# A change to a kernel

A Trainium2 kernel in raw Bass. Each change is traced through the code before it is run; then its result is given, and at the end why.

## The inputs

From the reference program:

~~~python
D_MODEL = 1024
BATCH = 1
SEQ = 256
DEPTH = 1
GRID_W = 64
CTX_LEN = 256
MLA_HEADS = 8
MLA_NOPE = 64
MLA_ROPE = 32
MLA_QK = MLA_NOPE + MLA_ROPE
MLA_V = 64
Q_LORA = 384
KV_LORA = 256
NA_HEADS = 8
NA_DIM = 64
NA_WIN_H = 8
NA_WIN_W = 16
MIX_WIDTH = MLA_HEADS * MLA_V + NA_HEADS * NA_DIM
Q_COLS = Q_LORA + NA_HEADS * NA_DIM
KV_COLS = KV_LORA + MLA_ROPE + 2 * NA_HEADS * NA_DIM
N_GROUPS = 4
EXPERTS_PER_GROUP = 4
N_EXPERTS = N_GROUPS * EXPERTS_PER_GROUP
TOP_K_IN_GROUP = 2
D_EXPERT = 512
Q_BLOCK = 128
ROPE_THETA = 10000.0
NORM_EPS = 1e-6
MASK_VALUE = -1e30
CHUNK = 64
D_MIX = D_MODEL
HEAD_DIM = 64
N_HEADS_A = 8
N_HEADS_B = 8
D_A = N_HEADS_A * HEAD_DIM
D_B = N_HEADS_B * HEAD_DIM
SG_BLOCK = 128
D_FF = 2816
CONV_W = 3
EPS = 1e-6
D_IN = 2 * D_A + 3 * D_B + N_HEADS_B
_drawn_inputs = setup_inputs
def setup_inputs(seed=0):
    out = dict(first_inputs(seed))
    for name, value in second_inputs(seed + 1).items():
        if name != "x":
            out[name + "_2"] = value
    return out
def setup_inputs(seed=0):
    import zlib
    import numpy as np
    out = dict(_drawn_inputs(seed))
    spreads = {}
    factors = {'b_mod': 2.728,
     'norm_attn_g': 8.0,
     'norm_ffn_g': 4.956,
     'q_a_norm_g': 8.0,
     'kv_a_norm_g': 8.0,
     'na_rel_bias': 4.467,
     'b_router_group': 8.0,
     'b_router_expert': 8.0,
     'norm_mix_g_2': 3.508,
     'sg_ln_g_2': 7.938,
     'norm_ffn_g_2': 11.191,
     'b_conv_2': 22.955,
     'norm_final_g_2': 21.554,
     'sg_b_2': 3.254}
    for name, (base, spread) in spreads.items():
        noise = np.random.default_rng([zlib.crc32(name.encode()), seed]).standard_normal(out[name].shape)
        drawn = base * np.exp(spread * noise) if base else spread * noise
        out[name] = __import__('jax').numpy.asarray(drawn.astype(out[name].dtype))
    for name, factor in factors.items():
        out[name] = (out[name] * factor).astype(out[name].dtype)
    return out
~~~

## The kernel

This version passes the check below. Parts that the changes do not touch are left out, as marked.

~~~python
from contextlib import ExitStack
import concourse.bass as bass
from concourse import mybir
P = 128
T = 256
D = 1024
KD = D // P
NT = T // P
H = 8
HD = 64
QK = 96
NOPE, ROPE = 64, 32
QL, KVL = 384, 256
GRID_W = 64
NE, NG, EG = 16, 4, 4
# ... lines 16 to 18 left out
EPS = 1e-6
BIG = 1e30
# ... lines 21 to 24 left out
AX = mybir.AxisListType.X
SLOTS = 6
SLOT = 4096
CAP = 64
NPAIR = NE // 2
N_MOD = 12
L_QL, L_MOD, L_NAQ, L_KVL, L_NAK, L_NAV, L_UQ, L_UKV = 0, 1, 5, 6, 7, 8, 9, 10
# ... lines 32 to 53 left out
    before = [m for m in range(n) if slot_of(m) == slot_of(n)]
    return before[-1] if before else None
def landed_count(n):
    first = L_IN2 if n >= L_IN2 else 0
    return 16 * sum(1 for m in range(first, n + 1) if slot_of(m) == slot_of(n))
def columns(widths):
    at, out = 0, {}
# ... lines 61 to 64 left out
VEC, NVEC = columns([("c", 16), ("b_mod", 48), ("g_attn", 8), ("g_ffn", 8), ("g_qa", 3), ("g_kva", 2),
                     ("g_final", 8), ("g_mix2", 8), ("g_ffn2", 8), ("b_conv", 44), ("w_conv", 132),
# ... lines 67 to 73 stand in the diff
PROD = ([("ql", i, "AD"[i % 2]) for i in range(3)] + [("naq", i, "AD"[i % 2]) for i in range(4)]
        + [("kvl", 0, "D"), ("kvl", 1, "A"), ("kr", 0, "D")]
        + [("nak", i, "AD"[i % 2]) for i in range(4)] + [("krs", 0, "D"), ("rotk", 0, "D")]
# ... lines 77 to 81 left out
W_IN = {"ql": (0, QL), "naq": (QL, 512), "kvl": (QL + 512, 288), "nak": (QL + 800, 512), "nav": (QL + 1312, 512)}
# ... lines 83 to 92 left out
def chunks(prod, loads, narrow):
    out = []
    for n, (kind, i, _e) in enumerate(prod):
        if kind in narrow:
            first, cols = narrow[kind]
# ... lines 98 to 102 left out
CHUNK1 = chunks(PROD, {"ql": L_QL, "kvl": L_KVL, "naq": L_NAQ, "nak": L_NAK, "nav": L_NAV},
# ... lines 104 to 106 left out
OUT1, OUT2 = len(CHUNK1), len(CHUNK2)
# ... lines 108 to 129 left out
def block_pair_kernel(nc, xT_d, ctxT_d, vec_d, row_d, con_d, w_mod, w_in, w_uq, w_ukv, bias_d, w_out,
                      wr_d, w_gate, w_up, w_down, w_in2, wf_d, sgw_d, w_out2, w_up2, w_down2, gfin_d, out_d):
    with ExitStack() as ctx:
        def sb(name, shape):
            return ctx.enter_context(nc.sbuf_tensor(name, shape, F32))
        def sem(name):
            return ctx.enter_context(nc.semaphore(name))
        banks = [ctx.enter_context(nc.psum_tensor(f"banks{i}", [P, 2, 512], F32)) for i in range(4)]
        bank = [banks[i // 2][:, i % 2, :] for i in range(8)]
        with ExitStack() as first:
            def sb_first(name, shape):
                return first.enter_context(nc.sbuf_tensor(name, shape, F32))
# ... lines 142 to 146 left out
        with ExitStack() as early:
            def sb_early(name, shape):
                return early.enter_context(nc.sbuf_tensor(name, shape, F32R))
# ... lines 150 to 159 left out
            h2tok_hi = sb_early("h2tok_hi", [P, NT, D])
        def sb_r(name, shape):
            return ctx.enter_context(nc.sbuf_tensor(name, shape, F32R))
# ... lines 163 to 170 left out
        xT = sb("xT", [P, KD, T])
        att = sb("att", [P, 4, 512])
        con = sb("con", [P, CON_ROPE])
# ... lines 174 to 176 left out
        rs = sb("rs", [P, 8])
# ... lines 178 to 187 left out
        small = sb("small", [P, 16, 32])
        posm = sb("posm", [P, 2 * NE])
        turns_f = sb("turns_f", [P, 3])
# ... lines 191 to 193 left out
        rstd, rope, lat = front[:, 0:512], front[:, 512:512 + NROPE], front[:, 512 + NROPE:512 + NROPE + 1792]
# ... lines 195 to 200 left out
        outtok = ring[:, 2, 0:2048].rearrange("p (q n) -> p q n", n=D)
        g_row = arena[:, 7168:8192]
        kT = arena[:, 0:4096].rearrange("p (h t) -> p h t", t=2 * T)
        bias = arena[:, 0:4096].rearrange("p (h q n) -> p h q n", q=NT, n=T)
# ... lines 205 to 210 stand in the diff
        pick_w = arena[:, 5120:5376].rearrange("p (q e s) -> p q e s", q=NT, s=CAP)
        xs = att[:, :, :].rearrange("p a (k s) -> p (a k) s", s=4 * CAP)
        hid = lat[:, 640:1152]
        hidT = lat[:, 1280:1792].rearrange("p (f s) -> p f s", s=2 * CAP)
# ... lines 215 to 242 left out
        ident = con[:, CON["ident"]:CON["ident"] + P]
# ... lines 244 to 247 left out
        namask = con[:, CON["namask"]:CON["namask"] + 64]
        same, turn, rot = (rope[:, CON[name] - CON_ROPE:CON[name] - CON_ROPE + P] for name in ("same", "turn", "rot"))
        cos, sin = (rope[:, CON[name] - CON_ROPE:CON[name] - CON_ROPE + T] for name in ("cos", "sin"))
        iota = con[:, CON["iota"]:CON["iota"] + CAP]
        pick20 = con[:, CON["pick20"]:CON["pick20"] + 20]
# ... lines 253 to 259 stand in the diff
        def chunk_src(chunk, c):
# ... lines 261 to 286 left out
        used = sem("used")
# ... lines 288 to 298 left out
        var = sem("var")
# ... lines 300 to 311 left out
        ATT = [{n: sem(f"{n}{i}") for n in ("scores", "maxed", "exped", "scaled", "turned", "pt", "pv", "out")}
               for i in range(2)]
        bias_ready = sem("bias_ready")
        proj_out, resid = sem("proj_out"), sem("resid")
        logits_part, logits_copied = sem("logits_part"), sem("logits_copied")
        wr_scaled, tok_sq, tok_inv = sem("wr_scaled"), sem("tok_sq"), sem("tok_inv")
# ... lines 318 to 323 stand in the diff
        silu_g, hid_made, hid_t, hidT_done = sem("silu_g"), sem("hid_made"), sem("hid_t"), sem("hidT_done")
        y_hi, y_lo, scattered = sem("y_hi"), sem("y_lo"), sem("scattered")
        scattered_bank, resid_m = sem("scattered_bank"), sem("resid_m")
# ... lines 327 to 360 left out
            return wide_lo, 4 * (n - L_UP + 1)
# ... lines 362 to 367 stand in the diff
            return bank[4 + m // 2][:, (m % 2) * T:(m % 2 + 1) * T]
# ... lines 369 to 380 left out
        KVL_FIRST = [p[:2] for p in PROD].index(("kvl", 0))
        UQ_FIRST = [p[:2] for p in PROD].index(("ur", 0))
        @block.sync
        def _(sp):
# ... lines 385 to 390 left out
            def w_in_part(name):
                first, width = W_IN[name]
# ... lines 393 to 416 left out
            def expert_load(i, j, done=None):
                stage, half, e = j // 4, j // 2 % 2, j % 2
                n = L_MOE + 2 * stage + e
                cols = slice(half * SLOT // 2, (half + 1) * SLOT // 2)
                dst, landed_at = ring[:, slot_of(n), cols], (landed, landed_later)[half][slot_of(n)]
                if done is not None:
                    dst, landed_at = done
                sp.dma_start(dst, (w_gate, w_up, w_down)[stage][i * 2 + e][:, cols]).then_inc(landed_at, 16)
# ... lines 425 to 429 left out
            def expert_loads(i, freed, js):
                for j in js:
                    sp.wait_ge(used, freed + (j + 1))
                    expert_load(i, j)
# ... lines 434 to 439 left out
            def spare_loads(i, freed):
                for j in range(8, 12):
                    sp.wait_ge(used, freed + (j + 1))
# ... lines 443 to 449 left out
            def odd_down_tiles(i, freed):
                for e in range(2):
                    expert_tile(i, 2, e, freed)
            def rest_of_window(done):
                expert_loads(1, done, (1, 3, 4, 5, 6, 7))
                expert_tile(2, 0, 0)
                spare_loads(2, done)
                shared_tiles(2, done + 12)
                gate_loads(3)
                odd_down_tiles(3, done + 12)
                shared_tiles(3, done + 24)
# ... lines 461 to 579 left out
        def _(act):
            steps = [0]
            def link(ins):
                steps[0] += 1
                ins.then_inc(astep, 1)
                act.wait_ge(astep, steps[0])
# ... lines 586 to 726 left out
            def norm(r, updated, beside, after):
                prefetch(ACT.Sqrt)
                for k in range(KD):
                    beside(k)
                    act.wait_ge(updated, k + 1)
                    nc.scalar.activation(sq[:, k, :], xT[:, k, :], ACT.Square).then_inc(squared, 1)
                after()
                act.wait_ge(var, NORM_STEP[r] + 1)
                nc.scalar.activation(rs[:, 0:2], rs[:, 0:2], ACT.Sqrt).then_inc(std, 1)
            prefetch(ACT.Sqrt)
# ... lines 737 to 760 stand in the diff
            act.wait_ge(turns_ready, 1)
            windows = act.value_load(turns_i[0:1, 0:1], min_val=1, max_val=T // CAP)
            with act.Fori(0, windows) as w:
                def inputs(count, b, k0):
                    act.wait_ge(gathered, count)
                    for k in range(2):
                        nc.scalar.activation(xs[:, k0 + k, :], bank[b][:, k * T:(k + 1) * T], ACT.Identity,
                                             bias=mod[:, 24 + k0 + k, 0:1], scale=A2[:, k0 + k:k0 + k + 1]).then_inc(xs_a, 1)
                def expert_pair(d, odd, gathers):
                    act.wait_ge(used, w * 96 + d * 24 + (12 * odd + 4))
# ... lines 771 to 774 left out
                    act.wait_ge(used, w * 96 + d * 24 + (12 * odd + 10))
                    act.wait_ge(scattered, w * 8 + d * 2 + (odd + 2))
                    nc.scalar.activation(ysb_hi[:, 0:512], bank[2][:, :], ACT.Identity, scale=slot_w[:, odd:odd + 1]
                                         ).then_inc(y_hi, 1)
                    if gathers:
                        inputs(w * 16 + d * 4 + 7, 0, 4)
                    act.wait_ge(used, w * 96 + d * 24 + (12 * odd + 12))
                    nc.scalar.activation(ysb_hi[:, 512:1024], bank[3][:, :], ACT.Identity, scale=slot_w[:, odd:odd + 1]
                                         ).then_inc(y_hi, 1)
                inputs(w * 16 + 1, 0, 0)
                inputs(w * 16 + 3, 2, 4)
                with act.Fori(0, NPAIR // 2 - 1) as d:
                    expert_pair(d, 0, False)
                    expert_pair(d, 1, True)
                expert_pair(NPAIR // 2 - 1, 0, False)
                expert_pair(NPAIR // 2 - 1, 1, False)
            prefetch(ACT.Sqrt)
            act.wait_ge(used, windows * 96)
            for k in range(KD):
                act.wait_ge(resid_m, k + 1)
                nc.scalar.activation(sq[:, k, :], xT[:, k, :], ACT.Square).then_inc(squared, 1)
            chunk_to_hi(1, CHUNK2, 0)
            act.wait_ge(var, NORM_STEP[2] + 1)
            nc.scalar.activation(rs[:, 0:4], rs[:, 0:4], ACT.Sqrt).then_inc(std, 1)
            for k in range(KD):
                act.wait_ge(normed, NORMED[2] + k + 1)
                nc.scalar.activation(h2_hi[:, k, :], h2[:, k, :], ACT.Copy).then_inc(h2_hi_done, 1)
                if k % 2 == 0 and k < 6:
                    chunk_to_hi(1, CHUNK2, 1 + k // 2)
            def out_of_psum2(n):
# ... lines 805 to 807 left out
                if kind == "u":
                    ins = nc.scalar.activation(ug[:, i, :], src[:, :], ACT.Gelu)
                elif kind == "va":
                    ins = nc.scalar.activation(vg[:, i, :], src[:, :], ACT.Gelu)
                elif kind == "nck":
                    ins = nc.scalar.activation(nck[:, 2 * i:2 * i + 2, :].rearrange("p a t -> p (a t)"), src[:, :],
                                               ACT.Copy, scale=-1.0)
                elif kind == "v":
                    ins = nc.scalar.activation(v2[:, i, :], src[:, :], ACT.Copy)
                elif kind == "q":
                    ins = nc.scalar.activation(q2[:, i, :], src[:, 0:T], ACT.Copy, scale=HD ** -0.5)
                elif kind == "k":
                    ins = nc.scalar.activation(k2[:, i, :], src[:, 0:T], ACT.Copy)
# ... lines 821 to 931 left out
        def _(pe):
# ... lines 933 to 1023 left out
            def clear(b):
                return nc.tensor.matmul(bank[b][:, :], zero.broadcast_to([P, P]), zero.broadcast_to([P, 512]),
                                        start=True, stop=False, skip_group_check=True)
            def stay_awake(n, b):
                for _ in range(n):
                    clear(b)
# ... lines 1030 to 1119 left out
            def values(units, A, i):
# ... lines 1121 to 1146 left out
            def pair_scores(s):
# ... lines 1148 to 1150 left out
                for e in range(2):
                    if a == 0:
                        lhs, rhs = qT[:, 2 * hp + e, q * P:(q + 1) * P], kT[:, 2 * hp + e, :]
                    else:
                        rows = slice(HD * e, HD * (e + 1))
# ... lines 1156 to 1184 left out
            def out_part(stage, chunk, c, m, ks):
                high, low = chunk_part(w_hi, chunk, c + m), chunk_part(w_lo, chunk, c + m)
                dst = bank[OUT_BANK[stage][m]][:, 0:T]
                for k in ks:
                    nc.tensor.matmul(dst, high[:, k, :], mix_hi[stage][:, k, :], start=(k == 0), stop=False)
                    nc.tensor.matmul(dst, low[:, k, :], mix_hi[stage][:, k, :], start=False, stop=False)
                    last = nc.tensor.matmul(dst, high[:, k, :], mix_lo[stage][:, k, :], start=False, stop=(k == KD - 1))
                return last
# ... lines 1193 to 1199 left out
            def turn_x(k):
# ... lines 1201 to 1209 stand in the diff
                return nc.tensor.matmul(bank[3][g:g + 32, cols], weights[:, k, :], moving, start=(k < 4), stop=(k >= 4),
                                        skip_group_check=True)
            def early_out(m, ks):
                out_split(0, OUT1, m)
# ... lines 1214 to 1236 left out
            pe.wait_ge(A["out"], 8)
# ... lines 1238 to 1261 stand in the diff
                order = (2, 3, 0, 1) if r == 2 else (0, 1)
# ... lines 1263 to 1284 left out
            nc.tensor.matmul(bank[3][:, 352:372], logit_parts[:, T:T + 1].broadcast_to([P, P]), pick20,
# ... lines 1286 to 1292 stand in the diff
            nc.tensor.matmul(bank[3][:, 384:400], upper_b, first_q, start=True, stop=True)
            nc.tensor.matmul(bank[3][:, 400:416], ones_b, first_q, start=True, stop=False)
# ... lines 1295 to 1303 stand in the diff
            def scatter(odd, ms, final=False):
                for m in ms:
# ... lines 1306 to 1308 left out
                    if final and m % 2 == 1 and m < KD - 1:
                        last.then_inc(scattered_bank, 1)
                if ms[-1] == KD - 1:
                    last.then_inc(scattered, 1)
            with pe.Fori(0, windows) as w:
                def gather(d, b, ks, parts):
                    for part in parts:
                        for k in ks:
                            dst = bank[b + (k - ks[0]) // 2][:, k % 2 * T:(k % 2 + 1) * T]
                            for q in range(NT):
                                last = nc.tensor.matmul(dst, part[:, q, k * P:(k + 1) * P],
                                                        picks_r[:, q * T:(q + 1) * T],
                                                        start=(part is h2tok_hi and q == 0 and k % 2 == 0),
                                                        stop=(part is h2tok_lo and q == NT - 1), skip_group_check=True)
                            if part is h2tok_lo and k % 2 == 1:
                                last.then_inc(gathered, 1)
# ... lines 1325 to 1340 left out
                def gate_or_up(n, k, odd):
                    if n == L_MOE and odd:
# ... lines 1343 to 1355 stand in the diff
                                at = CAP * (2 * odd + e)
                                last = nc.tensor.matmul(bank[2 + j][CAP * e:CAP * (e + 1), :],
                                                        xs[:, k, at:at + CAP], gate_or_up(n + e, k, odd),
                                                        start=(k == 0), stop=(k == KD - 1))
                                if k % 4 == 3:
                                    last.then_inc(used, 1)
                    if not first:
                        scatter(1 - odd, range(4))
                    pe.wait_ge(hid_made, w * 8 + d * 2 + (odd + 1))
                    for f in range(4):
                        last = nc.tensor.transpose(bank[2][:, f * P:(f + 1) * P], hid[:, f * P:(f + 1) * P], ident)
# ... lines 1367 to 1378 left out
                    for half in range(2):
# ... lines 1380 to 1386 left out
                        for f in range(4):
                            for e in range(2):
# ... lines 1389 to 1395 left out
                                if f == 3:
                                    last.then_inc(used, 1)
                        if gathers and half == 0:
                            pe.wait_ge(xs_a, w * 16 + d * 4 + 6)
                            pe.wait_ge(xs_d, w * 16 + d * 4 + 6)
                            gather(d + 1, 0, range(4, KD), (h2tok_hi, h2tok_lo))
                pe.wait_ge(picked_t, w * 4 + 1)
# ... lines 1403 to 1410 stand in the diff
                    expert_pair(d + 1, 0, False)
# ... lines 1412 to 1448 left out
            def product2(kind, i, parts=None):
# ... lines 1450 to 1453 left out
                done = True
# ... lines 1455 to 1459 left out
                elif kind in STRIPS2:
                    parts = range(4) if parts is None else parts
                    done = 3 in parts
# ... lines 1463 to 1465 left out
                elif kind in ("q", "k"):
                    parts = range(3) if parts is None else parts
                    done = 2 in parts
# ... lines 1469 to 1484 left out
            def spread_rows():
# ... lines 1486 to 1488 left out
                for j in range(2):
                    for i in range(4):
                        rows = slice(32 * i, 32 * i + H)
# ... lines 1492 to 1675 left out
        def _(dve):
            steps = [0]
            def link(ins):
                steps[0] += 1
                ins.then_inc(vstep, 1)
                dve.wait_ge(vstep, steps[0])
            V = nc.vector
            def bc(ap, axis, shape):
                return ap.unsqueeze(axis).broadcast_to(shape)
            def low_part(dst, src, high):
                return V.tensor_tensor(dst, src, high.bitcast(F32), ALU.subtract)
# ... lines 1687 to 1870 left out
            def scale(units, A, s):
# ... lines 1872 to 1877 left out
            def outputs(units, A, i):
# ... lines 1879 to 1883 left out
                low_part(mix_lo[1][:, k, :], src, high).then_inc(A["out"], 1)
# ... lines 1885 to 1893 left out
            cq = small[:, 3, 0:16]
            dve.wait_ge(in_row, 32)
# ... lines 1896 to 1907 stand in the diff
                dve.wait_ge(sumsq, SUMMED[r] + 2)
                link(V.tensor_scalar(rs[:, 0:2], bank[NORM_BANK[r]][:, 0:2], 1.0 / D, EPS, ALU.mult, ALU.add))
                V.reciprocal(rs[:, 0:2], rs[:, 0:2]).then_inc(var, 1)
                dve.wait_ge(spread, 3)
                for k in range(KD):
                    V.scalar_tensor_tensor(dst[:, k, :], xT[:, k, :], gain(k), bank[NORM_BANK[r]][:, T:2 * T],
# ... lines 1914 to 1961 stand in the diff
            def pick_first():
# ... lines 1963 to 1982 stand in the diff
                weights = small[:, :, :].rearrange("p a b -> p (a b)")
                def inputs(count, b, k0):
                    dve.wait_ge(gathered, count)
                    for k in range(2):
                        V.tensor_scalar(xs[:, k0 + k, :], bank[b][:, k * T:(k + 1) * T], A2[:, k0 + k:k0 + k + 1],
                                        mod[:, 24 + k0 + k, 0:1], ALU.mult, ALU.add).then_inc(xs_d, 1)
                def result_low(d, odd, half):
                    at = slice(512 * half, 512 * (half + 1))
                    dve.wait_ge(y_hi, w * 16 + d * 4 + (2 * odd + half + 1))
                    V.scalar_tensor_tensor(ysb_lo[:, at], bank[2 + half][:, :], slot_w[:, odd:odd + 1],
                                           ysb_hi[:, at].bitcast(F32), ALU.mult, ALU.subtract).then_inc(y_lo, 1)
# ... lines 1994 to 1999 stand in the diff
                                              .rearrange("p (e s) -> p e s", e=2),
                                              bc(weights[:, bass.ds(d * 4 + (2 * odd + 15 * 32 + NE * q), 2)], 2,
                                                 [P, 2, CAP]), ALU.mult)
                    ins.then_inc(picked, 1)
                    if gathers:
                        dve.wait_ge(picked, w * 8 + d * 2 + 2)
                        for q in range(NT):
                            ins = V.tensor_tensor(pick_t[:, q], bc(iota, 1, [P, 4, CAP]),
                                                  bc(posm[:, bass.ds(d * 4 + (NE * q + 4), 4)], 2, [P, 4, CAP]), ALU.is_equal)
                        ins.then_inc(picked_t, 1)
                    if last:
                        V.tensor_scalar(posm[:, :], posm[:, :], -float(CAP), None, ALU.add).then_inc(posm_moved, 1)
# ... lines 2012 to 2015 left out
                    dve.wait_ge(used, w * 96 + d * 24 + (12 * odd + 8))
# ... lines 2017 to 2021 left out
                    V.tensor_scalar(place[:, odd, :], bank[3][:, 0:T], 0.0, None, ALU.is_gt).then_inc(place_done, 1)
                    if gathers:
                        inputs(w * 16 + d * 4 + 6, 1, 2)
                    dve.wait_ge(place_done, w * 8 + d * 2 + (odd + 1))
                    result_low(d, odd, 0)
# ... lines 2027 to 2034 stand in the diff
                expert_pair(NPAIR // 2 - 1, 0, False)
                expert_pair(NPAIR // 2 - 1, 1, False, last=True)
            for m in range(KD):
                if m == KD - 2:
                    dve.wait_ge(scattered, windows * 8 + 2)
                elif m % 2 == 0:
                    dve.wait_ge(scattered_bank, windows * 3 + m // 2)
# ... lines 2042 to 2212 left out
def kernel(**inputs):
# ... lines 2214 to 2232 left out
    con = _np.zeros((P, NCON), _np.float32)
# ... lines 2234 to 2244 left out
    half = ROPE // 2
    inv = (_np.float32(10000.0) ** (-_np.arange(0, half, 2, dtype=_np.float32) / _np.float32(half))).astype(_np.float32)
    pos = _np.arange(T)
    ang = _np.concatenate([(pos // GRID_W).astype(_np.float32)[:, None] * inv,
# ... lines 2249 to 2255 stand in the diff
    con[:, CON["pick20"]:CON["pick20"] + 20] = i % 32 == _np.arange(20)
    q, k = _np.arange(T), _np.arange(T)
# ... lines 2258 to 2296 left out
~~~

## The check

Each version is built for the chip and then run in the instruction-level simulator with its race detector on. The run must end, and the outputs must be finite and agree with the reference within bounds. A version can fail by a data race, a semaphore race, a deadlock, NaN or inf, wrong values, a read of memory that it has not written, or a refusal by the build. The simulator fills memory that was never written with NaN and refuses most reads of bytes that still belong to an earlier tile.

## Change 1, to the kernel above

~~~diff
--- before.py
+++ after.py
@@ -67,7 +67,7 @@
                      ("sg_b", 8)])
 ROW, NROW = columns([("b_router", 20), ("f_bias", 8), ("sg_ln", 512)])
 CON, NCON = columns([("upper", 128), ("ones", 128), ("pick4", 4), ("pick8", 8), ("pick20", 20), ("ident", 128), ("tri", 128),
-                     ("namask", 64), ("desc", 4), ("iota", 64),
+                     ("namask", 64), ("below", 16), ("places", 20), ("fills", 2 * (T // CAP)), ("iota", 64),
                      ("same", 128), ("turn", 128), ("rot", 128), ("cos", T), ("sin", T)])
 CON_FIRST, CON_ROPE = CON["ident"], CON["same"]
 NROPE = NCON - CON_ROPE
@@ -205,6 +205,7 @@
         modp = mixT[:, :, :].rearrange("p a t -> p (a t)")
         modp2 = lat[:, 1280:1792]
         logit_parts = lat[:, 640:897]
+        ranked = lat[:, 900:1260]
         wr_x = lat[:, 1280:1536].rearrange("p (k n) -> p k n", n=32)
         h2tok, h2tok_lo = osb, h2_lo[:, :, :].rearrange("p (q a) t -> p q (a t)", q=NT)
         pick_t = picks_r[:, :].rearrange("p (q e s) -> p q e s", q=NT, s=CAP)
@@ -253,7 +254,9 @@
         pick8 = con[:, CON["pick8"]:CON["pick8"] + 8]
         pick8h = pick20[:, 0:H]
         pick4 = con[:, CON["pick4"]:CON["pick4"] + 4]
-        desc = con[:, CON["desc"]:CON["desc"] + 4]
+        below = con[:, CON["below"]:CON["below"] + 16].rearrange("p (i j) -> p i j", j=4)
+        places = con[:, CON["places"]:CON["places"] + 20].rearrange("p (r e) -> p r e", e=4)
+        fills = con[:, CON["fills"]:CON["fills"] + 2 * (T // CAP)]
         ptT1 = osb[:, :, :].rearrange("p e (j t) -> p e j t", t=T)
         def ptT(h):
             return big[:, 3072 + 512 * (h % 2):3584 + 512 * (h % 2)].rearrange("p (j t) -> p j t", t=T)
@@ -318,6 +321,7 @@
         logits, ediff, eexp = sem("logits"), sem("ediff"), sem("eexp")
         comb_done, counted, turns_ready = sem("comb_done"), sem("counted"), sem("turns_ready")
         tok_t, tok_a, tok_hi, tok_lo = sem("tok_t"), sem("tok_a"), sem("tok_hi"), sem("tok_lo")
+        weighed = sem("weighed")
         picked_t, posm_moved = sem("picked_t"), sem("posm_moved")
         picked, place_t, place_done = sem("picked"), sem("place_t"), sem("place_done")
         gathered, xs_a, xs_d = sem("gathered"), sem("xs_a"), sem("xs_d")
@@ -362,6 +366,7 @@
         def home(n):
             return arena[:, 4096:8192] if n == L_MOD + 2 else ring[:, slot_of(n), :]
         block = ctx.enter_context(nc.Block())
+        TOK_PIECES = ((0, slice(0, 512)), (1, slice(0, 384)), (1, slice(384, 512)))
         def xtok(q, half):
             return bank[4 + 2 * q + half]
         def yacc(m):
@@ -737,24 +742,22 @@
             for m in range(4):
                 act.wait_ge(proj_out, m + 1)
                 chunk_to_hi(0, CHUNK1, OUT1 + 4 + m)
-            for half in range(2):
-                act.wait_ge(tok_t, half + 1)
+            for n, (half, at) in enumerate(TOK_PIECES):
+                act.wait_ge(tok_t, n + 1)
                 for q in range(NT):
-                    nc.scalar.activation(att[:, 2 * half + q, :], xtok(q, half)[:, :], ACT.Square,
-                                         accum_out=rs[:, 2 * half + q:2 * half + q + 1]).then_inc(tok_sq, 1)
+                    to = (0, 2, 6)[n] + q
+                    nc.scalar.activation(att[:, 2 * half + q, at], xtok(q, half)[:, at], ACT.Square,
+                                         accum_out=rs[:, to:to + 1]).then_inc(tok_sq, 1)
             act.wait_ge(var, NORM_STEP[1] + 1)
             nc.scalar.activation(rs[:, 4:6], rs[:, 4:6], ACT.Sqrt).then_inc(std, 1)
+            act.wait_ge(tok_a, 6)
+            act.wait_ge(tok_inv, 1)
+            for half in range(2):
+                for q in range(NT):
+                    at = slice(half * 512, (half + 1) * 512)
+                    nc.scalar.activation(h2tok_hi[:, q, at], h2tok[:, q, at], ACT.Identity,
+                                         scale=rs[:, 4 + q:5 + q]).then_inc(tok_hi, 1)
             prefetch(ACT.Exp)
-            act.wait_ge(tok_inv, 1)
-            for q in range(NT):
-                for half in range(2):
-                    nc.scalar.activation(h2tok[:, q, half * 512:(half + 1) * 512], xtok(q, half)[:, :], ACT.Identity,
-                                         scale=rs[:, 4 + q:5 + q]).then_inc(tok_a, 1)
-            for q in range(NT):
-                for half in range(2):
-                    at = slice(half * 512, (half + 1) * 512)
-                    act.wait_ge(tok_a, 2 * q + half + 1)
-                    nc.scalar.activation(h2tok_hi[:, q, at], h2tok[:, q, at], ACT.Copy).then_inc(tok_hi, 1)
             act.wait_ge(ediff, 1)
             nc.scalar.activation(small[:, 0:2, 0:20], small[:, 0:2, 0:20], ACT.Exp).then_inc(eexp, 1)
             prefetch(ACT.Silu)
@@ -1201,9 +1204,9 @@
                 pe.wait_ge(resid, k + 1)
                 for q in range(NT):
                     last = nc.tensor.matmul(xtok(q, k // 4)[:, (k % 4) * P:(k % 4 + 1) * P], xT[:, k, q * P:(q + 1) * P],
-                                            ident, is_transpose=True, start=(k % 4 == 0), stop=(k % 4 == 3),
+                                            ident, is_transpose=True, start=(k % 4 == 0), stop=(k % 4 >= 2),
                                             skip_group_check=True)
-                if k % 4 == 3:
+                if k in (3, 6, 7):
                     last.then_inc(tok_t, 1)
             def router(k, cols, weights, moving):
                 g = 32 * (k % 4)
@@ -1238,24 +1241,30 @@
             for m in range(KD):
                 out_split(0, OUT1, m)
                 out_bank_free(0, m, resid)
-                last = out_part(0, CHUNK1, OUT1, m, range((6, 6, 7)[m] if m < 3 else 0, KD))
+                if m < KD - 1:
+                    last = out_part(0, CHUNK1, OUT1, m, range((6, 6, 7)[m] if m < 3 else 0, KD))
+                else:
+                    out_part(0, CHUNK1, OUT1, m, range(4))
+                    turn_x(6)
+                    router(6, slice(0, T), wr_x, xT[:, 6, :])
+                    last = out_part(0, CHUNK1, OUT1, m, range(4, KD))
                 last.then_inc(proj_out, 1)
                 if m == 1:
                     pe.wait_ge(in_row, 32)
                     pe.wait_ge(wr_scaled, 1)
                     for k in range(KD):
                         router(k, slice(T, T + 1), wr, mod[:, 24 + k, 0:1])
-                if m >= 2:
+                if 2 <= m < 6:
                     turn_x(m - 2)
                 if m == 5:
                     for k in range(4):
                         router(k, slice(0, T), wr_x, xT[:, k, :])
-            turn_x(6)
-            for k in range(4, 7):
-                router(k, slice(0, T), wr_x, xT[:, k, :])
-            pe.wait_ge(resid, KD)
+                if m == 6:
+                    for k in (4, 5):
+                        turn_x(k)
+                        router(k, slice(0, T), wr_x, xT[:, k, :])
+            turn_x(7)
             router(7, slice(0, T), wr_x, xT[:, 7, :]).then_inc(logits_part, 1)
-            turn_x(7)
             def norm_sum(r, meanwhile=lambda: None):
                 n = 2 if r == 2 else 1
                 sums = bank[NORM_BANK[r]]
@@ -1286,7 +1295,11 @@
                              start=True, stop=True).then_inc(logits, 1)
             def ones_and_zeros(t):
                 return t.bitcast(mybir.dt.bfloat16).rearrange("p (n two) -> p n two", two=2)[:, :, 1]
-            stay_awake(16, 2)
+            pe.wait_ge(tok_sq, 6)
+            pe.wait_ge(tok_a, 6)
+            for b in range(4):
+                clear(4 + b).then_inc(scattered_bank if b < 2 else scattered, 1)
+            stay_awake(11, 2)
             pe.wait_ge(comb_done, 1)
             first_q, second_q = (ones_and_zeros(small[:, 14, NE * q:NE * (q + 1)]) for q in range(NT))
             upper_b, ones_b = ones_and_zeros(upper), ones_and_zeros(ones)
@@ -1295,9 +1308,6 @@
             nc.tensor.matmul(bank[3][:, 400:416], upper_b, second_q, start=False, stop=True)
             nc.tensor.matmul(bank[3][:, 416:432], ones_b, first_q, start=True, stop=False)
             nc.tensor.matmul(bank[3][:, 416:432], ones_b, second_q, start=False, stop=True).then_inc(counted, 1)
-            for b in range(4):
-                pe.wait_ge(tok_a, (1, 2, 3, 4)[b])
-                clear(4 + b).then_inc(scattered_bank if b < 2 else scattered, 1)
             stay_awake(3, 2)
             pe.wait_ge(turns_ready, 1)
             windows = pe.value_load(turns_i[0:1, 0:1], min_val=1, max_val=T // CAP)
@@ -1343,13 +1353,15 @@
                         return odd_gate(k // 4).rearrange("p (k n) -> p k n", n=FE)[:, k % 4, :]
                     return slot(n, KD)[:, k, :]
                 def expert_pair(d, odd, gathers, first=False, halves=False):
-                    if not odd:
+                    if not odd and not first:
                         pe.wait_ge(xs_a, w * 16 + d * 4 + 4)
                         pe.wait_ge(xs_d, w * 16 + d * 4 + 4)
                     for j in range(2):
                         n = L_MOE + 2 * j
                         pe.wait_ge(y_lo, w * 16 + d * 4 + (2 * odd + j + 1))
                         for k in range(KD):
+                            if first and j == 0 and not odd:
+                                pe.wait_ge(xs_a if k % 4 < 2 else xs_d, w * 16 + (k // 4 * 2 + k % 2 + 1))
                             for e in range(2):
                                 if k % 4 == 0:
                                     arrived(n + e, k // 4, d, odd, halves)
@@ -1403,8 +1415,10 @@
                 pe.wait_ge(y_lo, w * 16 + 2)
                 pe.wait_ge(tok_hi, 4)
                 gather(0, 0, range(KD), (h2tok_hi,))
+                pe.wait_ge(tok_lo, 2)
+                gather(0, 0, range(4), (h2tok_lo,))
                 pe.wait_ge(tok_lo, 4)
-                gather(0, 0, range(KD), (h2tok_lo,))
+                gather(0, 2, range(4, KD), (h2tok_lo,))
                 expert_pair(0, 0, False, first=True, halves=True)
                 expert_pair(0, 1, True, halves=True)
                 with pe.Fori(0, NPAIR // 2 - 2) as d:
@@ -1896,12 +1910,20 @@
             V.tensor_tensor(wr_x, wr[:, :, :], bc(A2[:, :], 2, [P, KD, 32]), ALU.mult).then_inc(wr_scaled, 1)
             for odd in range(2):
                 V.memset(slot_w[:, odd:odd + 1], 0.0).then_inc(y_lo, 1)
+            def tokens_copied(n):
+                half, at = TOK_PIECES[n]
+                dve.wait_ge(tok_t, n + 1)
+                for q in range(NT):
+                    V.tensor_copy(h2tok[:, q, 512 * half + at.start:512 * half + at.stop], xtok(q, half)[:, at]
+                                  ).then_inc(tok_a, 1)
             for m in range(KD):
                 dve.wait_ge(proj_out, m + 1)
                 V.scalar_tensor_tensor(xT[:, m, :], bank[OUT_BANK[0][m]][:, 0:T], mod[:, 16 + m, 0:1], xT[:, m, :],
                                        ALU.mult, ALU.add).then_inc(resid, 1)
                 if m < 4:
                     chunk_to_lo(0, CHUNK1, OUT1 + 4 + m)
+                if m in (5, 6):
+                    tokens_copied(m - 5)
             def norm(r, gain, dst):
                 dve.wait_ge(sumsq, SUMMED[r] + 1)
                 V.tensor_copy(rstd[:, 0:T], bank[NORM_BANK[r]][:, 0:T]).then_inc(sums_copied, 1)
@@ -1914,48 +1936,46 @@
                                            ALU.mult, ALU.mult).then_inc(normed, 1)
             dve.wait_ge(logits_part, 1)
             V.tensor_copy(logit_parts, bank[3][:, 0:T + 1]).then_inc(logits_copied, 1)
+            tokens_copied(2)
             dve.wait_ge(tok_sq, 4)
             link(V.tensor_tensor(rs[:, 4:6], rs[:, 0:2], rs[:, 2:4], ALU.add))
-            V.tensor_scalar(rs[:, 4:6], rs[:, 4:6], 1.0 / D, EPS, ALU.mult, ALU.add).then_inc(var, 1)
-            small_rows = [small[:, n:n + 2, 0:20] for n in range(0, 14, 2)]
-            added, ones1, ones2, both_, best, values, marks = small_rows
+            link(V.tensor_scalar(rs[:, 4:6], rs[:, 4:6], 1.0 / D, EPS, ALU.mult, ALU.add))
+            dve.wait_ge(tok_sq, 6)
+            V.scalar_tensor_tensor(rs[:, 4:6], rs[:, 6:8], 1.0 / D, rs[:, 4:6], ALU.mult, ALU.add).then_inc(var, 1)
+            added, best = small[:, 0:2, 0:20], small[:, 8:10, 0:5]
+            values, worse, signs = ranked[:, 0:40], ranked[:, 40:200], ranked[:, 200:360]
+            rank, taken = worse[:, 0:40], worse[:, 40:80]
             def rows(t):
                 return t.rearrange("p q (r e) -> p q r e", e=4)
-            def per_row(t, n=0):
-                return t[:, :, n:n + 5]
-            def over_row(t):
-                return t.unsqueeze(3).broadcast_to([P, NT, 5, 4])
+            def per_token(t):
+                return t.rearrange("p (q r e) -> p q r e", q=NT, e=4)
+            def pairs(t):
+                return t.rearrange("p (x i j) -> p x i j", i=4, j=4)
+            each = values.rearrange("p (x e) -> p x e", e=4)
             dve.wait_ge(logits, 1)
             link(V.tensor_tensor(added[:, 0, :], bank[3][:, 352:372], row[:, ROW["b_router"]:ROW["b_router"] + 20], ALU.add))
             dve.wait_ge(std, NORM_STEP[1] + 1)
             V.reciprocal(rs[:, 4:6], rs[:, 4:6]).then_inc(tok_inv, 1)
             dve.wait_ge(tok_inv, 1)
             for q in range(NT):
-                ins = V.scalar_tensor_tensor(values[:, q, :], bank[3][:, 288 + 32 * q:308 + 32 * q], rs[:, 4 + q:5 + q],
-                                             added[:, 0, :], ALU.mult, ALU.add)
+                ins = V.scalar_tensor_tensor(values[:, 20 * q:20 * q + 20], bank[3][:, 288 + 32 * q:308 + 32 * q],
+                                             rs[:, 4 + q:5 + q], added[:, 0, :], ALU.mult, ALU.add)
             link(ins)
-            def top(of, n, onehot):
-                link(V.tensor_reduce(per_row(best, n), rows(of), AX, ALU.max))
-                link(V.tensor_tensor(rows(marks), rows(of), over_row(per_row(best, n)), ALU.is_equal))
-                link(V.tensor_tensor(rows(marks), rows(marks),
-                                     desc.unsqueeze(1).unsqueeze(1).broadcast_to([P, NT, 5, 4]), ALU.mult))
-                link(V.tensor_reduce(per_row(best, n + 5), rows(marks), AX, ALU.max))
-                link(V.tensor_tensor(rows(onehot), rows(marks), over_row(per_row(best, n + 5)), ALU.is_equal))
-            top(values, 0, ones1)
-            link(V.scalar_tensor_tensor(both_, ones1, -BIG, values, ALU.mult, ALU.add))
-            top(both_, 10, ones2)
-            link(V.tensor_tensor(both_, ones1, ones2, ALU.add))
+            link(V.tensor_tensor(pairs(worse), bc(each, 2, [P, 10, 4, 4]), bc(each, 3, [P, 10, 4, 4]), ALU.is_ge))
+            link(V.tensor_tensor(pairs(worse), pairs(worse), bc(below, 1, [P, 10, 4, 4]), ALU.mult))
+            link(V.tensor_tensor(pairs(signs), pairs(worse), worse.rearrange("p (x i j) -> p x j i", i=4, j=4), ALU.subtract))
+            link(V.tensor_reduce(rank.rearrange("p (x i) -> p x i", i=4), pairs(signs), AX, ALU.add))
+            link(V.tensor_tensor(per_token(taken), per_token(rank), bc(places, 1, [P, NT, 5, 4]), ALU.is_lt))
             chosen = small[:, 14, :].rearrange("p (q g e) -> p q g e", q=NT, g=NG)
-            V.tensor_tensor(chosen, rows(both_)[:, :, 1:5, :], ones1[:, :, 0:4].unsqueeze(3).broadcast_to([P, NT, NG, EG]),
+            V.tensor_tensor(chosen, per_token(taken)[:, :, 1:5, :], bc(per_token(taken)[:, :, 0, :], 3, [P, NT, NG, EG]),
                             ALU.mult).then_inc(comb_done, 1)
-            V.tensor_tensor(rows(added), rows(values), over_row(per_row(best)), ALU.subtract).then_inc(ediff, 1)
+            link(V.tensor_reduce(best, per_token(values), AX, ALU.max))
+            V.tensor_tensor(rows(added), per_token(values), bc(best, 3, [P, NT, 5, 4]), ALU.subtract).then_inc(ediff, 1)
             dve.wait_ge(counted, 1)
-            top_n, windows_f = turns_f[:, 0:1], turns_f[:, 1:2]
+            top_n, over = turns_f[:, 0:1], ranked[:, 120:120 + 2 * (T // CAP)]
             link(V.tensor_reduce(top_n, bank[3][:, 416:432], AX, ALU.max))
-            link(V.tensor_scalar(windows_f, top_n, float(CAP), 1.0, ALU.is_gt, ALU.add))
-            for c in range(2, T // CAP):
-                link(V.scalar_tensor_tensor(windows_f, top_n, float(c * CAP), windows_f, ALU.is_gt, ALU.add))
-            link(V.tensor_scalar(turns_f[:, 2:3], windows_f, -1.0, None, ALU.add))
+            link(V.tensor_tensor(over, top_n.broadcast_to([P, 2 * (T // CAP)]), fills, ALU.is_gt))
+            link(V.tensor_reduce(turns_f[:, 1:3], over.rearrange("p (n c) -> p n c", n=2), AX, ALU.add))
             V.tensor_copy(turns_i[:, :], turns_f[:, 1:3]).then_inc(turns_ready, 1)
             link(V.tensor_tensor(posm[:, :], bank[3][:, 384:416], small[:, 14, :], ALU.mult))
             slots = posm[:, :].rearrange("p (q e) -> p q e", q=NT)
@@ -1963,20 +1983,13 @@
                 V.tensor_tensor(pick_t[:, :, :, :], iota.unsqueeze(1).unsqueeze(1).broadcast_to([P, NT, 4, CAP]),
                                 bc(slots[:, :, 0:4], 3, [P, NT, 4, CAP]), ALU.is_equal).then_inc(picked_t, 1)
             pick_first()
-            for q in range(NT):
-                for half in range(2):
+            for half in range(2):
+                for q in range(NT):
                     at = slice(half * 512, (half + 1) * 512)
-                    dve.wait_ge(tok_hi, 2 * q + half + 1)
-                    low_part(h2tok_lo[:, q, at], h2tok[:, q, at], h2tok_hi[:, q, at]).then_inc(tok_lo, 1)
-            weight_sum, group_sum = rs[:, 0:2], rs[:, 2:4]
-            flat = small[:, 15, :].rearrange("p (q n) -> p q n", q=NT)
-            dve.wait_ge(eexp, 1)
-            link(V.tensor_reduce(group_sum, added[:, :, 0:4], AX, ALU.add))
-            link(V.tensor_tensor(flat, small[:, 14, :].rearrange("p (q n) -> p q n", q=NT), added[:, :, 4:20], ALU.mult))
-            link(V.tensor_reduce(weight_sum, flat, AX, ALU.add))
-            link(V.tensor_tensor(weight_sum, weight_sum, group_sum, ALU.mult))
-            link(V.reciprocal(weight_sum, weight_sum))
-            link(V.tensor_tensor(flat, flat, bc(weight_sum, 2, [P, NT, NE]), ALU.mult))
+                    dve.wait_ge(tok_a, 6)
+                    dve.wait_ge(tok_hi, 2 * half + q + 1)
+                    V.scalar_tensor_tensor(h2tok_lo[:, q, at], h2tok[:, q, at], rs[:, 4 + q:5 + q],
+                                           h2tok_hi[:, q, at].bitcast(F32), ALU.mult, ALU.subtract).then_inc(tok_lo, 1)
             dve.wait_ge(turns_ready, 1)
             windows = dve.value_load(turns_i[0:1, 0:1], min_val=1, max_val=T // CAP)
             with dve.Fori(0, windows) as w:
@@ -1994,6 +2007,7 @@
                 def expert_pair(d, odd, gathers, last=False):
                     if not odd:
                         dve.wait_ge(picked_t, w * 4 + d + 1)
+                        dve.wait_ge(weighed, w * 6 + 6)
                     for q in range(NT):
                         ins = V.tensor_tensor(pick_w[:, q],
                                               picks_r[:, P * odd + T * q:P * odd + T * q + P].bitcast(F32)
@@ -2027,8 +2041,24 @@
                     if gathers:
                         inputs(w * 16 + d * 4 + 8, 1, 6)
                     result_low(d, odd, 1)
+                def token_weights():
+                    weight_sum, group_sum = rs[:, 0:2], rs[:, 2:4]
+                    flat = small[:, 15, :].rearrange("p (q n) -> p q n", q=NT)
+                    dve.wait_ge(eexp, 1)
+                    V.tensor_reduce(group_sum, added[:, :, 0:4], AX, ALU.add).then_inc(weighed, 1)
+                    V.tensor_tensor(flat, small[:, 14, :].rearrange("p (q n) -> p q n", q=NT), added[:, :, 4:20], ALU.mult
+                                    ).then_inc(weighed, 1)
+                    dve.wait_ge(weighed, w * 6 + 2)
+                    V.tensor_reduce(weight_sum, flat, AX, ALU.add).then_inc(weighed, 1)
+                    dve.wait_ge(weighed, w * 6 + 3)
+                    V.tensor_tensor(weight_sum, weight_sum, group_sum, ALU.mult).then_inc(weighed, 1)
+                    dve.wait_ge(weighed, w * 6 + 4)
+                    V.reciprocal(weight_sum, weight_sum).then_inc(weighed, 1)
+                    dve.wait_ge(weighed, w * 6 + 5)
+                    V.tensor_tensor(flat, flat, bc(weight_sum, 2, [P, NT, NE]), ALU.mult).then_inc(weighed, 1)
                 inputs(w * 16 + 2, 1, 2)
                 inputs(w * 16 + 4, 3, 6)
+                token_weights()
                 with dve.Fori(0, NPAIR // 2 - 1) as d:
                     expert_pair(d, 0, False)
                     expert_pair(d, 1, True)
@@ -2249,7 +2279,11 @@
                            (pos % GRID_W).astype(_np.float32)[:, None] * inv], axis=1).T
     con[:, CON["cos"]:CON["cos"] + T] = _np.tile(_np.cos(ang), (8, 1))
     con[:, CON["sin"]:CON["sin"] + T] = _np.tile(_np.sin(ang), (8, 1))
-    con[:, CON["desc"]:CON["desc"] + 4] = [4.0, 3.0, 2.0, 1.0]
+    con[:, CON["below"]:CON["below"] + 16] = (_np.arange(4)[None] < _np.arange(4)[:, None]).reshape(16)
+    con[:, CON["places"]:CON["places"] + 20] = (_np.arange(4)[None] - _np.array([2, 1, 1, 1, 1])[:, None]).reshape(20)
+    fills = _np.tile(CAP * _np.arange(T // CAP), 2)
+    fills[0], fills[T // CAP] = -1, 2 * T
+    con[:, CON["fills"]:CON["fills"] + 2 * (T // CAP)] = fills
     con[:, CON["iota"]:CON["iota"] + CAP] = 1 + _np.arange(CAP)
     con[:, CON["pick4"]:CON["pick4"] + 4] = i % 32 == _np.arange(4)
     con[:, CON["pick8"]:CON["pick8"] + 8] = i % 32 == 2 * _np.arange(8)
~~~

### Trace

1. Hunks in order.
   - `CON`: `desc` (4 columns) becomes `below` 16, `places` 20, `fills` 8, all between `ident` and `same`.
   - `ranked = lat[:, 900:1260]` is new, with views for the new constants.
   - Semaphore `weighed` and `TOK_PIECES` are new.
   - ACT: squares run in three pieces into `rs` 0:2, 2:4, 6:8. `h2tok_hi` is made directly with the scale.
   - PE `turn_x`: `tok_t` now rises at k = 3, 6, 7. Turns and router parts move into the projection loop.
   - PE: the clears of banks 4 to 7 move ahead, waiting on `tok_sq` 6 and `tok_a` 6.
   - PE `expert_pair`: the up-front `xs_a`/`xs_d` wait is dropped when `first`, and per-k waits replace it.
   - PE: the low gather is split in two halves.
   - DVE: `tokens_copied`, a new ranking, new window counts, scaled `h2tok_lo`, and `token_weights` inside the window loop.
   - Host: constant values.

2. Do the constants have a writer? The three ranges lie after `CON["ident"]`, as `desc` did, and the host fills each. `con` grows by 40 floats, 160 bytes a partition; the total cannot be formed. `below[i,j]` is 1 for j < i.

3. Is the ranking right? `bc(each, 2)` gives v_j and `bc(each, 3)` gives v_i, so `worse[i,j]` is (v_j >= v_i) for j < i after the mask. `signs[a,b] = worse[a,b] - worse[b,a]`. Its sum is the true rank of a minus (3 - a). `places` holds a - c, with c = 2 for the group row and 1 for the others. The test becomes rank < 1 for groups and rank < 2 for experts, ties going to the lower index. `chosen` multiplies by the group's own flag. Every step has `link`, and the patterns have three free dimensions. This closes.

4. Window counts: `fills` is -1, 64, 128, 192, then 512, 64, 128, 192. With top_n = 100 the halves sum to 2 and 1, that is, windows and windows - 1. `over` is `ranked[120:128]`; `taken` is `ranked[80:120]`, so they do not meet. `hid` (`lat` 640:1152) overlaps `ranked`, but its last reads precede the `turns_ready` increment on DVE, and the window loops wait for that. Closed.

5. Token statistics: `tok_sq` reaches 2, 4, 6. DVE adds pieces 0 and 1 after 4, scales and adds EPS, then after 6 adds `rs[:, 6:8]` / D. The mean square is complete before `var`. `rs` has 8 columns. Closed.

6. Is `turn_x(7)` ordered behind the readers of the same banks? `turn_x(6)` raises `tok_t` to 2. ACT then squares `xtok(q, 1)[:, 0:384]` in banks 5 and 7. `turn_x(7)` writes columns 384:512 of those banks and waits only for `resid` 8. DVE's copy of piece 1 is issued before its last `resid` increment, so DVE stands ahead of it. No printed wait on PE names `tok_sq` before `turn_x(7)`: `pe.wait_ge(tok_sq, 6)` comes later. The bytes are disjoint, but the Trainium skill's PSUM page says a TensorE write and a ScalarE read of one bank and quadrant collide even at disjoint columns. This is a possible bank conflict.

7. Do ACT and DVE read one bank together? Both wait for `tok_t >= n + 1` and start with `xtok(0, half)`. Nothing orders the Square against the `tensor_copy`. The same page counts two engines' reads as a collision. Whether the simulator reports read against read is not shown. It remains open.

8. High and low tokens: ACT waits for `tok_a` 6 and `tok_inv` 1, then makes the pieces in half-major order. DVE waits for `2 * half + q + 1`, which matches. `tok_lo` 2 covers both q of half 0, which is columns 0:512, k 0 to 3. `gather(0, 2, range(4, KD), ...)` uses banks 2 + (k - 4)//2 = 2, 3, the banks the high gather used for those k. `gathered` still rises for banks 0, 1, 2, 3 in order. Closed.

9. Per-k counts of the first pair, w = 0: k = 0, 1 wait for `xs_a` 1, 2; k = 2, 3 for `xs_d` 1, 2; k = 4, 5 for `xs_a` 3, 4; k = 6, 7 for `xs_d` 3, 4. ACT's `inputs` fill xs 0, 1 then 4, 5, and DVE's fill 2, 3 then 6, 7. Each `xs` slice is therefore ready for its reader.

10. Did the old wait protect anything besides `xs`? The gathered tokens for k = 4, 5 lie in bank 2, read by ACT in `inputs(w * 16 + 3, 2, 4)`, which issues `xs[:, k0 + k, :], bank[b][:, k * T:(k + 1) * T]`. The first expert product writes `bank[2 + j][CAP * e:CAP * (e + 1), :]`; for j = 0 that is bank 2, all 512 columns, with `start=(k == 0)`.
    Trip w = 0, j = 0, k = 0: PE waits for `y_lo >= 1`, already met by the two `slot_w` memsets. Next comes `xs_a >= 1`, met when ACT finishes xs 0. `arrived` concerns the weights; its body is left out, but its arguments name only the load, half and pair. Then PE writes bank 2, partitions 0:64 for e = 0 and 64:128 for e = 1.
    ACT at that count has still to produce xs 1 from bank 0, then xs 4 and xs 5 from bank 2. These give `xs_a` 3 and 4, which PE awaits only at k = 4 and 5, after k = 0 to 3 have each written bank 2.

11. Could anything else hold PE back? PE's own `gathered` increment for bank 2 orders the gather before ACT's read, not that read before the next write. `y_lo` 1 is met before the window. The deleted waits, `xs_a >= w*16+4` and `xs_d >= w*16+4`, were the ones that put the bank 2 read ahead. On later windows `y_lo` at w*16 + 1 belongs to the previous window's results, so the same gap returns.
    Bank 3, read by `inputs(w * 16 + 4, 3, 6)` on DVE, is written only at j = 1, after k = 7 has waited for `xs_d` 4. Only bank 2 is exposed.

12. `token_weights`: six `weighed` increments a window, all on DVE, with waits at 2, 3, 4, 5 and at 6 in the pairs. It recomputes the same values from `added` and `small[:, 14]`. Closed.

13. Weighing: the new `first` path lets a matmul with start overwrite bank 2 while ACT has not read the gathered tokens for k = 4, 5. The bytes are the same, and no wait orders the two. This is met on every schedule as an unordered pair. If the overwrite lands first the values are wrong too, but the detector should name the race. Steps 6 and 7 point to the same class, possibly earlier. The forecast is a data race in PSUM.

Verdict before the run: it fails with a data race (chance of passing: 4 in 100).

### Result

The version failed with a data race.

~~~text
PsumBankConflict: PSUM bank conflict (core 0): Activation READ(banks2) and the earlier DVE READ(banks2) both use PSUM bank 4, partitions 0-31, and nothing orders them: the earlier instruction is DVE instruction #216 and engine Activation is only synchronized with DVE instructions through #212.
Prior Instruction I-6138 : DVE TensorCopy wait:S[tok_t]>=1 out=[dt.float32@osb_set:[[2048, 128], [1, 512]]] in=[dt.float32@banks2_set:[[1024, 128], [1, 512]]]  update:S[tok_a]++1
Current Instruction I-940 : ACT Activation wait:S[tok_t]>=1 out=[dt.float32@att_set:[[2048, 128], [1, 512]], dt.float32@rs_set:[[8, 128], [1, 1]]] in=[dt.float32@banks2_set:[[1024, 128], [1, 512]], 0, 1, 0] func=ActivationFunctionType.Square  update:S[tok_sq]++1
~~~

## Trying a fix

Step 7: DVE's `tensor_copy` and ACT's `Square`, both on `tok_t` >= 1, read bank 4, `xtok(0, 0)`, unordered; ACT knows DVE through #212, not #216. Squaring the copy `h2tok` after `tok_a` cures this and step 6. Step 10's bank 2 slip needs `xs_a` 4 first.

~~~diff
--- before.py
+++ after.py
@@ -744,8 +744,9 @@
                 chunk_to_hi(0, CHUNK1, OUT1 + 4 + m)
             for n, (half, at) in enumerate(TOK_PIECES):
-                act.wait_ge(tok_t, n + 1)
+                act.wait_ge(tok_a, 2 * n + 2)
                 for q in range(NT):
                     to = (0, 2, 6)[n] + q
-                    nc.scalar.activation(att[:, 2 * half + q, at], xtok(q, half)[:, at], ACT.Square,
+                    nc.scalar.activation(att[:, 2 * half + q, at],
+                                         h2tok[:, q, 512 * half + at.start:512 * half + at.stop], ACT.Square,
                                          accum_out=rs[:, to:to + 1]).then_inc(tok_sq, 1)
             act.wait_ge(var, NORM_STEP[1] + 1)
@@ -1362,5 +1363,6 @@
                         for k in range(KD):
                             if first and j == 0 and not odd:
-                                pe.wait_ge(xs_a if k % 4 < 2 else xs_d, w * 16 + (k // 4 * 2 + k % 2 + 1))
+                                pe.wait_ge(xs_a if k % 4 < 2 else xs_d,
+                                           w * 16 + (4 if k < 2 else k // 4 * 2 + k % 2 + 1))
                             for e in range(2):
                                 if k % 4 == 0:
~~~

ACT no longer reads the `xtok` banks, so neither DVE's copies nor `turn_x(7)` can meet it there. `tok_a` reaches 2, 4 and 6 without needing ACT's squares, so the new waits close no cycle. The first product now follows ACT's reads of bank 2, and DVE's slices keep their per-k waits. No space is added. The risk lies in the left-out bodies and in another fault hidden behind the first, such as an unordered bank elsewhere. Chance of passing: 77 in 100.

The patched version passed the check.

The pass bears out step 7's pair: ACT now squares the `h2tok` copies, so DVE alone reads the `xtok` banks there; a chip was not tried. It is a cure that gives up squaring beside the copy, and `2 * n + 2` holds q = 0 until both copies are done. At k = 0 PE now awaits all four ACT slices. No run tested that bank 2 hunk alone, so it is not proven.

## Why change 1 failed

Two engines may not access one bank and quadrant together, reads included; the Trainium skill's PSUM page gives the rule. Before the change ACT alone made the squares and the `h2tok` copies from `xtok`, so its own queue kept them apart.

A chip could give wrong results too, wherever the two reads overlap in time: that page measured ScalarE read against VectorE read as `PSUM_COLLISION` with mostly wrong data.

The trace in hindsight. The forecast was right, but its leading ground, bank 2 in steps 10 and 11, is not the reported pair. Step 7 named that pair exactly, then left it open; the result settles that the checker counts read against read.

The squares precede the window loop, so step 7's pair is met before bank 2. Step 3, "Every step has `link`": `chosen` ends in `.then_inc(comb_done, 1)`. Step 11 credits both deleted waits with ordering the bank 2 read; only `xs_a` counts ACT's read of that bank, while `xs_d` counts DVE's slices.

By the printed waits the bank 2 overwrite is unordered too, with the body of `arrived` left out, but the failing run stopped before it. The patched version puts `xs_a` 4 of the window ahead of the first expert product's write there. Step 6's `turn_x(7)` conflict is also gone, since the squares no longer read PSUM.

To carry over. When a change gives a second engine its own access to a PSUM bank and quadrant that another engine also accesses, check that waits order the two accesses, even if both are reads or their columns are disjoint; a shared wait on the producer, such as `tok_t`, does not order them.
